# A change to a kernel

A Trainium2 kernel in Tile for eight cores. Each change is traced through the code before it is run; then its result is given, and at the end why.

## The inputs

From the reference program:

~~~python
D_MODEL = 1024
BATCH = 1
SEQ = 256
DEPTH = 2
GROUP_HEADS = 4
HEAD_DIM = 64
GROUP_WIDTH = GROUP_HEADS * HEAD_DIM
N_GROUPS = 4
D_MIX = N_GROUPS * GROUP_WIDTH
BLOCK = 128
RET_CHUNK = 128
MLA_Q_RANK = 256
MLA_KV_RANK = 128
MLA_NOPE = 64
MLA_ROPE = 32
MLA_V = 64
ROPE_BASE = 10000.0
FORGET_BIAS_INIT = 4.0
PEER_HEADS = 8
PEER_KEYS = 128
PEER_EXPERTS = PEER_KEYS * PEER_KEYS
PEER_HALF = 128
PEER_QDIM = 2 * PEER_HALF
PEER_TOPK = 16
PEER_CHUNK = 128
EPS = 1e-6
IN_SPLITS = (GROUP_WIDTH,) * 4 + (GROUP_WIDTH,) * 3 + (GROUP_HEADS,) + (GROUP_WIDTH,) * 3 + (MLA_Q_RANK, MLA_KV_RANK, MLA_ROPE)
D_IN = sum(IN_SPLITS)
kernel_name = 'hybrid_ret_fox_sb_mla_peer'
_drawn_inputs = setup_float32
def setup_float32(seed: int = 0) -> dict:
    key = jax.random.key(0)
    ks = jax.random.split(key, 16)
    f32 = jnp.float32
    def normal(k, shape, scale):
        return jax.random.normal(k, shape, f32) * scale
    def gain(k, shape):
        return 1.0 + 0.02 * jax.random.normal(k, shape, f32)
    return {
        'x': normal(ks[0], (BATCH, SEQ, D_MODEL), 1.0),
        'norm_mix': gain(ks[1], (DEPTH, D_MODEL)),
        'w_in': normal(ks[2], (DEPTH, D_MODEL, D_IN), D_MODEL ** -0.5),
        'b_forget': FORGET_BIAS_INIT + 0.5 * jax.random.normal(ks[3], (DEPTH, GROUP_HEADS), f32),
        'norm_cq': gain(ks[4], (DEPTH, MLA_Q_RANK)),
        'norm_ckv': gain(ks[5], (DEPTH, MLA_KV_RANK)),
        'w_uq': normal(ks[6], (DEPTH, MLA_Q_RANK, GROUP_HEADS * (MLA_NOPE + MLA_ROPE)), MLA_Q_RANK ** -0.5),
        'w_ukv': normal(ks[7], (DEPTH, MLA_KV_RANK, GROUP_HEADS * (MLA_NOPE + MLA_V)), MLA_KV_RANK ** -0.5),
        'head_gain': gain(ks[8], (DEPTH, D_MIX)),
        'w_out': normal(ks[9], (DEPTH, D_MIX, D_MODEL), D_MIX ** -0.5),
        'norm_ffn': gain(ks[10], (DEPTH, D_MODEL)),
        'w_query': normal(ks[11], (DEPTH, D_MODEL, PEER_HEADS * PEER_QDIM), D_MODEL ** -0.5),
        'sub_keys': normal(ks[12], (DEPTH, PEER_HEADS, 2, PEER_KEYS, PEER_HALF), PEER_HALF ** -0.5),
        'expert_u': normal(ks[13], (DEPTH, PEER_EXPERTS, D_MODEL), D_MODEL ** -0.5),
        'expert_v': normal(ks[14], (DEPTH, PEER_EXPERTS, D_MODEL), PEER_HEADS ** -0.5),
        'norm_final': gain(ks[15], (D_MODEL,)),
    }
def setup_float32(seed=0):
    import zlib
    import numpy as np
    out = dict(_drawn_inputs(seed))
    spreads = {}
    factors = {'norm_cq': 3.09, 'norm_final': 2.886}
    for name, (base, spread) in spreads.items():
        noise = np.random.default_rng([zlib.crc32(name.encode()), seed]).standard_normal(out[name].shape)
        drawn = base * np.exp(spread * noise) if base else spread * noise
        out[name] = __import__('jax').numpy.asarray(drawn.astype(out[name].dtype))
    for name, factor in factors.items():
        out[name] = (out[name] * factor).astype(out[name].dtype)
    return out
def setup_inputs():
    return {k: jnp.asarray(v).astype(jnp.bfloat16) for k, v in setup_float32(0).items()}
~~~

## The kernel

This version passes the check below. Parts that the changes do not touch are left out, as marked.

~~~python
import numpy as np
import ml_dtypes
import concourse.bass as bass
from concourse import mybir
from concourse.kernels.custom_comms.mesh import tile_mesh_allgather_device, tile_mesh_alltoall_device
BF = mybir.dt.bfloat16
F32 = mybir.dt.float32
F16 = mybir.dt.float16
I32 = mybir.dt.int32
ACT = mybir.ActivationFunctionType
OP = mybir.AluOpType
AX = mybir.AxisListType
RG = [list(range(8))]
ALL = ("core_a", "core_b", "hbm")
HD4 = ("core_a", "core_b")
EPS = 1e-6
BIG = -1e30
NC_ = 54
RQ, RK, RV, RGT, FQ, FK, FV, FF, SQ, SK, SV, CQ, CKV, KR = (
    0, 256, 512, 768, 1024, 1280, 1536, 1792, 1796, 2052, 2308, 2564, 2820, 2948)
RECTS = [(0, 1, 16), (1, 2, 8), (2, 4, 5), (4, 8, 3), (8, 16, 1)]
def input_shard_spec():
# ... lines 23 to 34 left out
def _tables():
# ... lines 36 to 40 left out
    def rope_rows(inv):
        ang = (pos[None, :] * inv[:, None]).astype(f32)
        c, s = np.cos(ang), np.sin(ang)
        return np.concatenate([c, c, -s, s], 0)
# ... lines 45 to 58 left out
        st = np.where(rel > 0, 0.0, BIG).astype(f32).reshape(2, 128, 128).transpose(1, 0, 2).reshape(128, 256)
# ... lines 60 to 66 left out
    kp = np.arange(128)
# ... lines 68 to 81 left out
    iota = np.tile(np.arange(128, dtype=f32)[None, :], (128, 1))
    c_b = np.concatenate([ident, fa, fd, iota, uneg, np.tile(code[None, :], (128, 1)),
                          np.tile((code * 16384)[None, :], (128, 1))], 1).astype(ml_dtypes.bfloat16)
    return per_f, per_b, c_f.astype(f32), c_b
def kernel(tc, ins, outs):
    nc = tc.nc
    V, S, G, T, SY = nc.vector, nc.scalar, nc.gpsimd, nc.tensor, nc.sync
# ... lines 89 to 95 left out
    own = pid % 2
    E = mybir.EngineType
# ... lines 98 to 104 left out
    ):
        def ps(shape, dt=F32):
            return pp.tile(shape, dt, tag="ps", name="ps")
        turn = [0]
        def stream():
            turn[0] += 1
            return turn[0] % 4
        def gather(out, src):
            tile_mesh_allgather_device(tc, out, src, "R p f -> S p R f", replica_groups=RG, stream=stream())
        def exchange(out, src):
            tile_mesh_alltoall_device(tc, out, src, replica_groups=RG, stream=stream())
        def f1(name):
            return kp.tile([128, 256], F32, name=name, tag="f1", bufs=6)
        x_nat = kp.tile([128, 2, 1024], BF, name="x_nat", tag="b4", bufs=3)
        xsrc = ins["x"][0].rearrange("(b p) d -> p b d", p=128)
        cb = cp.tile([128, 640 + 2 * NC_], BF, name="cb")
        vr = cp.tile([8, 128], BF, name="vr")
        vrB = cp.tile([6, 128], BF, name="vrB")
        vrC = cp.tile([8, 128], BF, name="vrC")
# ... lines 124 to 130 left out
        bfg = cp.tile([1, 2], BF, name="bfg")
        pf = cp.tile([128, 512], F32, name="pf")
        decay, ropeQ, ropeQD = pf[:, 0:256], pf[:, 256:384], pf[:, 384:512]
        cf = cp.tile([128, 512], F32, name="cf")
        ropeK, ropeKD = cf[:, 0:256], cf[:, 256:512]
        pb = cp.tile([128, 528], BF, name="pb")
        maskb, strictT, sel = pb[:, 0:256], pb[:, 256:512], pb[:, 512:528]
        x_own = cp.tile([128, 2, 128], BF, name="x_own")
# ... lines 139 to 144 left out
        def gain_row(l, c):
            return lambda: SY.dma_start(vrC[4 + 2 * l + c:5 + 2 * l + c, :].rearrange("a (e d) -> a e d", e=2),
                                        ins["head_gain"][l:l + 1, :].rearrange("a (e f) -> a e f", e=4)[:, 2 * c:2 * c + 2, bass.ds(hd * 64, 64)])
        rows += [gain_row(l, c) for l in range(2) for c in range(2)]
        def load_tables():
            SY.dma_start(cf[:], d_cf[:, :])
            rows.pop(0)()
            SY.dma_start(pf[:], d_pf[bass.ds(pid, 1), :, :].rearrange("a p f -> (a p) f"))
            rows.pop(0)()
            SY.dma_start(pb[:], d_pb[bass.ds(pid, 1), :, :].rearrange("a p f -> (a p) f"))
            rows.pop(0)()
        def alloc_win():
            t = {}
            t["kA"] = wp.tile([128, 8, 128], BF, name="kA")
            t["kBC"] = wp.tile([128, 8, 128], BF, name="kBC")
            t["cD"] = wp.tile([128, 8, 416], BF, name="cD")
            t["v"] = wp.tile([128, 8, 256], BF, name="vw")
            t["qA"] = wp.tile([128, 8, 128], BF, name="qA")
            t["qBC"] = wp.tile([128, 8, 128], BF, name="qBC")
            t["misc"] = wp.tile([128, 8, 128], BF, name="miscw")
            t["ff"] = wp.tile([128, 8, 4], BF, name="ffw")
            t["uq"] = wp.tile([128, 2, 128], BF, name="uqw")
            t["ukv"] = wp.tile([128, 128], BF, name="ukvw")
# ... lines 168 to 170 left out
            def col(dst, base):
                return lambda: slow(SY.dma_start(dst, w[:, :, bass.ds(hd * 64 + base, 64)]))
            def misc():
                SY.dma_start(t["ff"][:], w[:, :, FF:FF + 4])
            def up():
                SY.dma_start(t["uq"][:, :, 0:96], ins["w_uq"][l].rearrange("(c p) f -> p c f", p=128))
                SY.dma_start(t["ukv"][:], ins["w_ukv"][l])
# ... lines 178 to 184 left out
        def rot_misc(t, eng):
            eng.memset(t["misc"][:, :, 0:64], 0.0)
            eng.tensor_copy(t["misc"][:, :, 64:96], t["cD"][:, :, 384:416])
            eng.tensor_copy(t["misc"][:, :, 96:112], t["cD"][:, :, 400:416])
            eng.tensor_copy(t["misc"][:, :, 112:128], t["cD"][:, :, 384:400])
            eng.tensor_copy(t["misc"][:, :, 0:1], t["ff"][:, :, bass.ds(hd, 1)])
        def rot_up(t, eng):
            eng.tensor_copy(t["uq"][:, :, 96:112], t["uq"][:, :, 80:96])
            eng.tensor_copy(t["uq"][:, :, 112:128], t["uq"][:, :, 64:80])
        def rot_qk(t, eng):
            for n in ("kA", "qA"):
                eng.tensor_copy(t[n][:, :, 64:96], t[n][:, :, 32:64])
                eng.tensor_copy(t[n][:, :, 96:128], t[n][:, :, 0:32])
        def load_wout(l):
            wo = wp.tile([128, 2, 4, 128], BF, name="wo")
            for ty in range(4):
                SY.dma_start(wo[64 * (ty % 2):64 * (ty % 2) + 64, ty // 2, :, :],
                             ins["w_out"][l, 256 * ty:256 * ty + 256, :].rearrange("(h d) c -> d h c", d=64))
            return wo
        def load_wq(l):
            wq = wp.tile([128, 8, 256], BF, name="wq")
            for c in range(2):
                slow(SY.dma_start(wq[:, 4 * c:4 * c + 4, :], ins["w_query"][l, 512 * c:512 * c + 512, :].rearrange("(k p) c -> p k c", p=128)))
            ky = wp.tile([128, 2, 128], BF, name="ky", bufs=2)
            SY.dma_start(ky[:], ins["sub_keys"][l, 0].rearrange("h n c -> n h c"))
            return wq, ky
        def make_keyT(ky):
            kt_ps = ps([128, 256], BF)
            for hf in range(2):
                T.transpose(kt_ps[:, hf * 128:hf * 128 + 128], ky[:, hf, :], ident)
            keyT = wp.tile([128, 256], F32, name="keyT", bufs=2)
            V.tensor_copy(keyT[:], kt_ps[:])
            return keyT
        chain = {"n": 0, "last": []}
        built, sumsq_at = [], []
        def slow(d):
            n = chain["n"]
            if n and len(chain["last"]) >= n:
                tc.add_manual_dep(d.ins, chain["last"][-n], mybir.DependencyInfo(
                    mybir.DependencyClass.Sync, mybir.DependencyReason.DATA), reason="prefetch pacing")
            chain["last"].append(d.ins.name)
            return d
        class Experts:
            def __init__(self, l, m0, k1):
                self.l, self.m0, self.k1, self.nd, self.nt, self.nv = l, m0, k1, 0, 0, 0
                self.uT = wp.tile([128, 8, 2048], BF, name="uT")
                self.v = wp.tile([128, 16, 1024], BF, name="vexp")
                step = 8 // (8 - k1) if k1 < 8 else 1
                self.groups = [(m, step, k1) for m in range(m0, 16, step)] if k1 < 8 else []
                self.groups += [(m, 1, 0) for m in range(m0)]
                self.order = list(range(m0, 16)) + list(range(m0))
            def u_flip(self):
                e0 = self.m0 * 128
                for k in range(self.k1):
                    SY.dma_start_transpose(self.uT[:, k, e0:], ins["expert_u"][self.l, e0:, k * 128:k * 128 + 128])
            def u_dma(self, n):
                for g in range(self.nd, min(len(self.groups), self.nd + n)):
                    m, c, k0 = self.groups[g]
                    slow(SY.dma_start(self.v[:, g, :].rearrange("p (a d) -> p a d", a=c),
                                      ins["expert_u"][self.l, m * 128:(m + c) * 128, k0 * 128:].rearrange("(a p) d -> p a d", p=128)))
                    self.nd = g + 1
            def u_tr(self, n, engines="H"):
                for g in range(self.nt, min(len(self.groups), self.nt + n)):
                    m, c, k0 = self.groups[g]
                    nk = 8 - k0
                    tp = ps([128, 8, 128], BF)
                    for a in range(c):
                        for k in range(nk):
                            T.transpose(tp[:, k * c + a, :], self.v[:, g, (a * nk + k) * 128:(a * nk + k + 1) * 128], ident)
                    dst = self.uT[:, k0:8, m * 128:(m + c) * 128]
                    src = tp[:].rearrange("p (k a) e -> p k (a e)", a=c)
                    h = nk // 2
                    if engines[g % len(engines)] == "A":
                        S.activation(dst, src, ACT.Copy)
                    else:
                        V.tensor_copy(dst[:, 0:h], src[:, 0:h])
                        S.activation(dst[:, h:nk], src[:, h:nk], ACT.Copy)
                    self.nt = g + 1
            def v_dma(self, n):
                for m in (list(range(len(self.groups), 16)) + list(range(len(self.groups))))[self.nv:self.nv + n]:
                    slow(SY.dma_start(self.v[:, m, :], ins["expert_v"][self.l, m * 128:m * 128 + 128, :]))
                self.nv = min(16, self.nv + n)
# ... lines 267 to 279 left out
        ones_b = cp.tile([128, 128], BF, name="ones_b")
        V.memset(ones_b[:], 1.0)
        ones_f = cp.tile([128, 128], F32, name="ones_f")
        V.memset(ones_f[:], 1.0)
        neg1_f = cp.tile([128, 128], F32, name="neg1_f")
        V.memset(neg1_f[:], -1.0)
        epst = cp.tile([128, 1], F32, name="epst")
        V.memset(epst[:], EPS)
        bfs = cp.tile([1, 2], F32, name="bfs")
        zcol = cp.tile([128, 4], F32, name="zcol")
        V.memset(zcol[:], 1.0)
        ident_h = cp.tile([128, 128], F16, name="ident_h")
        V.tensor_copy(ident_h[:], ident)
        ident_f = cp.tile([128, 128], F32, name="ident_f")
        V.tensor_copy(ident_f[:], ident)
        uneg = cp.tile([128, 128], F32, name="uneg")
        V.tensor_copy(uneg[:], uneg_b)
        iota_i = cp.tile([128, 128, 8], F16, name="iota_i")
        ix = cp.tile([128, 256], I32, name="ix")
        vec = cp.tile([128, 22], F32, name="vec")
        def rsq(out, ss, n, bias):
            S.activation(out, ss, ACT.Ln, bias=bias, scale=1.0 / n)
            S.activation(out, out, ACT.Exp, scale=-0.5)
        def ln_exp_tables():
            S.preload_act_table_set("natural_log_exp_and_others")
        def warm(n):
            p = ps([128, 256]) if n else None
            for _ in range(n):
                T.matmul(p[:], ident, cb[:, 0:256], start=True, stop=True)
        def send_ss(xres):
            sq = kp.tile([128, 256], BF, name="sqx")
            S.activation(sq[:], xres[:], ACT.Square)
            p = ps([128, 2])
            for b in range(2):
                T.matmul(p[:, b:b + 1], sq[:, b * 128:b * 128 + 128], ones_b[:, 0:1], start=True, stop=True)
            s2 = kp.tile([128, 2], F32, name="s2", bufs=2)
            r2 = kp.tile([128, 8, 2], F32, name="r2", bufs=2)
            V.tensor_copy(s2[:], p[:])
            gather(r2[:].bitcast(I32), s2[:].bitcast(I32))
            return r2
        def send_x(xres, snd):
            rcv = kp.tile([128, 8, 256], F16, name="rcv", tag="rcv", bufs=2)
            gather(rcv[:], snd[:])
            return rcv, send_ss(xres)
        def spread(ss, out):
            hl = kp.tile([128, 2, 2], BF, name="hl", bufs=2)
            V.tensor_copy(hl[:, 0], ss[:])
            V.tensor_tensor(hl[:, 1], ss[:], hl[:, 0], OP.subtract)
            p = ps([128, 2, 128])
            for b in range(2):
                for q in range(2):
                    T.matmul(p[:, b, :], hl[:, q, b:b + 1].to_broadcast([128, 128]), ident, start=(q == 0), stop=(q == 1))
            lr = f1("lnr")
            S.activation(lr[:], p[:].rearrange("p a b -> p (a b)"), ACT.Ln, bias=epst[:], scale=1.0 / 1024)
            S.activation(out, lr[:], ACT.Exp, scale=-0.5)
        def sumsq(r2):
            ss = kp.tile([128, 2], F32, name="ssx", bufs=2)
            sumsq_at.append(V.tensor_reduce(ss[:], r2[:].rearrange("p r b -> p b r"), AX.X, OP.add).ins.name)
            return ss
        class Projections:
            def __init__(self, w, X):
                self.w, self.X, self.b = w, X, {}
                self.p_ckv = ps([128, 256])
                self.p = pq.tile([128, 2, 256], F32, name="px")
            def run(self, p, wt, blocks):
                blocks = [b for b in blocks if b not in self.b.setdefault(id(p), [])]
                self.b[id(p)] += blocks
                for k in range(8):
                    if len(blocks) == 2:
                        T.matmul(p.rearrange("p (b t) -> p b t", b=2), wt[:, k, :], self.X[:, :, k, :], start=(k == 0), stop=(k == 7))
                    else:
                        b = blocks[0]
                        T.matmul(p[:, b * 128:b * 128 + 128], wt[:, k, :], self.X[:, b, k, :], start=(k == 0), stop=(k == 7))
            def ckv(self, blocks=(0, 1)):
                self.a_ckv = getattr(self, "a_ckv", None) or self.p_ckv[:]
                self.run(self.a_ckv, self.w["cD"][:, :, 256:384], blocks)
            def misc(self, blocks=(0, 1)):
                self.a_misc = getattr(self, "a_misc", None) or self.p[:, 0]
                self.run(self.a_misc, self.w["misc"], blocks)
            def kbc(self, blocks=(0, 1)):
                self.a_kbc = getattr(self, "a_kbc", None) or self.p[:, 1]
                self.run(self.a_kbc, self.w["kBC"], blocks)
        def phase_a(l, X, ss, w, wo, xres, bg, pre=None):
            xq = kp.tile([128, 8, 128], F16, name="xq", tag="b2", bufs=4)
            V.tensor_copy(xq[:].unsqueeze(1), X[:, bass.ds(own, 1)])
            def projT(wt, rhs, n):
                p = ps([128, n])
                for k in range(8):
                    T.matmul(p[:], wt[:, k, :], rhs[:, k, :], start=(k == 0), stop=(k == 7))
                return p
            rrep = kp.tile([128, 256], F32, name="rrep")
            late = callable(ss)
            if not late:
                spread(ss, rrep[:])
            pre = pre or Projections(w, X)
            pre.ckv()
            p_ckv = pre.p_ckv
            p_cq = [projT(w["cD"][:, :, c * 128:c * 128 + 128], xq, 128) for c in range(2)]
            if late:
                ss = ss()
                spread(ss, rrep[:])
            rqrep = rrep[:, bass.ds(own * 128, 128)]
            ckv = kp.tile([128, 256], F16, name="ckv")
            V.tensor_tensor(ckv[:], p_ckv[:], rrep[:], OP.mult)
            sq = kp.tile([128, 256], F16, name="sq_kv")
            V.tensor_tensor(sq[:], ckv[:], ckv[:], OP.mult)
            cq = kp.tile([128, 2, 128], F16, name="cq")
            for c in range(2):
                V.tensor_tensor(cq[:, c, :], p_cq[c][:], rqrep, OP.mult)
            sqq = kp.tile([128, 2, 128], F16, name="sq_q")
            V.tensor_tensor(sqq[:], cq[:], cq[:], OP.mult)
            p_s = ps([128, 256])
            T.matmul(p_s[:], ones_b[:], sq[:], start=True, stop=True)
            rkv = f1("rkv")
            rsq(rkv[:], p_s[:], 128, epst[:])
            pre.misc()
            p_misc = pre.p[:, 0]
            p_sq = ps([128, 128])
            for c in range(2):
                T.matmul(p_sq[:], ones_b[:], sqq[:, c, :], start=(c == 0), stop=(c == 1))
            rcq = kp.tile([128, 128], F32, name="rcq")
            rsq(rcq[:], p_sq[:], 256, epst[:])
            r = kp.tile([128, 2], F32, name="rA")
            rsq(r[:], ss[:], 1024, epst[:])
            krs = f1("krs")
            G.tensor_tensor(krs[64:128, :], rrep[64:128, :], ropeKD[64:128, :], OP.mult)
            ropeQr = kp.tile([128, 128], F32, name="ropeQr")
            G.tensor_tensor(ropeQr[:], ropeQ, rqrep, OP.mult)
            ropeKr = f1("ropeKr")
            G.tensor_tensor(ropeKr[:], ropeK, rrep[:], OP.mult)
            bg(3)
            kD = kp.tile([128, 256], F16, name="kD")
            ckvn = kp.tile([128, 256], F16, name="ckvn")
            cqn = kp.tile([128, 2, 128], F16, name="cqn")
            V.scalar_tensor_tensor(ckvn[:], ckv[:], vec[:, 16 + l:17 + l], rkv[:], OP.mult, OP.mult)
            pre.kbc()
            p_kbc = pre.p[:, 1]
            ff = kp.tile([1, 3, 256], F32, name="ffrow", tag="ffrow")
            V.tensor_tensor(ff[:, 0, :], p_misc[0:1], rrep[0:1, :], OP.mult)
            for c in range(2):
                V.scalar_tensor_tensor(cqn[:, c, :], cq[:, c, :], vec[:, 12 + 2 * l + c:13 + 2 * l + c], rcq[:], OP.mult, OP.mult)
            p_kn = ps([64, 256])
            T.matmul(p_kn[:], w["ukv"][:, 0:64], ckvn[:], start=True, stop=True)
            S.activation(kD[0:64, :], p_kn[:], ACT.Copy)
            p_qbc = projT(w["qBC"], xq, 128)
            kBC = kp.tile([128, 256], F16, name="kBCa")
            V.tensor_tensor(kBC[:], p_kbc, rrep[:], OP.mult)
            V.tensor_tensor(kD[64:128, :], p_misc[64:128], krs[64:128, :], OP.mult)
            p_uq = ps([128, 128])
            for c in range(2):
                T.matmul(p_uq[:], w["uq"][:, c, :], cqn[:, c, :], start=(c == 0), stop=(c == 1))
            S.activation(ff[:, 1, :], ff[:, 0, :], ACT.Abs, bias=bfs[:, l:l + 1])
            S.activation(ff[:, 1, :], ff[:, 1, :], ACT.Exp, scale=-1.0)
            S.activation(ff[:, 1, :], ff[:, 1, :], ACT.Ln, bias=1.0)
            qBC = kp.tile([128, 128], F16, name="qBCa")
            V.scalar_tensor_tensor(qBC[:], p_qbc[:], 0.125, rqrep, OP.mult, OP.mult)
            qDp = kp.tile([128, 128], F16, name="qDp")
# ... lines 437 to 439 left out
            for b in range(2):
                T.matmul(zc[:, b, :], kBC[64:128, b * 128:b * 128 + 128], qBC[64:128, :], start=False, stop=False, skip_group_check=True)
            zf = zc[:].rearrange("p a b -> p (a b)")
            p_fd = ps([128, 128])
            T.matmul(p_fd[:], fold_d, qDp[:], start=True, stop=True)
            qD = kp.tile([128, 128], F16, name="qDa")
            S.activation(qD[:], p_fd[:], ACT.Copy)
            p_qa = projT(w["qA"], xq, 128)
            ab = f1("c_ab")
            S.activation(ab[:], zf, ACT.Abs)
            S.activation(ab[:], ab[:], ACT.Exp, scale=-1.0)
            S.activation(ab[:], ab[:], ACT.Ln, bias=1.0)
            V.tensor_scalar(ff[:, 2, :], ff[:, 0, :], bfs[:, l:l + 1], 0.0, OP.add, OP.min)
            V.tensor_tensor_scan(ff[:, 0, :], ff[:, 1, :], ff[:, 2, :], 0.0, OP.add, OP.subtract)
            sd = ps([128, 256])
            T.matmul(sd[:], ident, maskb, start=True, stop=False)
            T.matmul(sd[:], qD[:], kD[:], start=False, stop=True)
            st = kp.tile([128, 20], F32, name="st")
            V.tensor_reduce(st[:, 2:3], sd[:], AX.X, OP.max, negate=True)
            spl = f1("c_sp")
            V.scalar_tensor_tensor(spl[:], zf, 0.0, ab[:], OP.max, OP.add)
            qAp = kp.tile([128, 128], F16, name="qAp")
            V.tensor_tensor(qAp[:], p_qa[:], ropeQr[:], OP.mult)
            vv = kp.tile([128, 2, 192], F16, name="vv")
            def value(b):
                p = ps([128, 192])
                for k in range(8):
                    T.matmul(p[:], X[:, b, k, :], w["v"][:, k, 0:192], start=(k == 0), stop=(k == 7))
                return p
            bg(4)
            p_fa = ps([128, 128])
            bg(5)
            sb = ps([128, 256])
            T.matmul(sb[:], ident, maskb, start=True, stop=False)
            T.matmul(sb[:], qBC[0:64, :], kBC[0:64, :], start=False, stop=False)
            T.matmul(sb[:], ones_f[0:1, :], ff[:, 0, :], start=False, stop=True)
            p_ka = ps([128, 256])
            for k in range(8):
                T.matmul(p_ka[:].rearrange("p (b t) -> p b t", b=2), w["kA"][:, k, :], X[:, :, k, :], start=(k == 0), stop=(k == 7))
# ... lines 479 to 481 left out
            wc = kp.tile([128, 256], F16, name="c_w")
            V.tensor_reduce(st[:, 1:2], sb[:], AX.X, OP.max, negate=True)
            T.matmul(p_fa[:], fold_a, qAp[:], start=True, stop=True)
            pv = [value(0)]
            p_g = ps([128, 64])
            for k in range(8):
                T.matmul(p_g[:], xq[:, k, :], w["v"][:, k, 192:256], start=(k == 0), stop=(k == 7))
            eD = kp.tile([128, 256], F16, name="sm_e", bufs=2)
            S.activation(eD[:], sd[:], ACT.Exp, bias=st[:, 2:3], accum_out=zcol[:, 3:4])
            eB = kp.tile([128, 256], F16, name="sm_e", bufs=2)
            S.activation(eB[:], sb[:], ACT.Exp, bias=st[:, 1:2], accum_out=zcol[:, 1:2])
            qA = kp.tile([128, 128], F16, name="qAa")
            S.activation(qA[:], p_fa[:], ACT.Copy)
            S.activation(wc[:], zf, ACT.Exp)
            rq = kp.tile([128, 1], F32, name="rq")
            V.tensor_copy(rq[:], r[:, bass.ds(own, 1)])
            kA = kp.tile([128, 256], F16, name="kAa")
            V.tensor_tensor(kA[:], p_ka[:], ropeKr[:], OP.mult)
            sa = ps([128, 2, 128])
            for b in range(2):
                T.matmul(sa[:, b, :], kA[:, b * 128:b * 128 + 128], qA[:], start=True, stop=True)
            def tr_e(e):
                tp = ps([128, 2, 128], F16)
                for b in range(2):
                    T.transpose(tp[:, b, :], e[:, b * 128:b * 128 + 128], ident_h[:])
                eT = kp.tile([128, 2, 128], F16, name="sm_eT", bufs=2)
                V.tensor_copy(eT[:], tp[:])
                return eT
            g = kp.tile([128, 4, 64], F32, name="gate", tag="f1", bufs=6)
            V.tensor_scalar(g[:, 0, :], p_g[:], rq[:], None, OP.mult)
            V.tensor_scalar(g[:, 1, :], g[:, 0, :], -80.0, None, OP.max)
            S.activation(g[:, 2, :], g[:, 1, :], ACT.Exp, scale=-1.0)
            eDT = tr_e(eD)
            bg(6)
            pv.append(value(1))
            wa = kp.tile([128, 256], F16, name="a_w")
            V.tensor_tensor(wa[:], sa[:].rearrange("p a b -> p (a b)"), decay, OP.mult)
            S.activation(vv[:, 0, :], pv[0][:], ACT.Copy, scale=r[:, 0:1])
            S.activation(vv[:, 1, :], pv[1][:], ACT.Copy, scale=r[:, 1:2])
            eBT = tr_e(eB)
            p_vd = ps([128, 2, 64])
            for b in range(2):
                T.matmul(p_vd[:, b, :], ckvn[:, b * 128:b * 128 + 128], w["ukv"][:, 64:128], start=True, stop=True)
            vD = kp.tile([128, 2, 64], F16, name="vD")
            S.activation(vD[:], p_vd[:], ACT.Copy)
            O1 = ps([128, 2, 64])
            O2 = ps([128, 2, 64])
            for b in range(2):
# ... lines 530 to 535 left out
            O_a = kp.tile([128, 64], F32, name="O_a")
            V.tensor_reduce(st[:, 3:4], O1[:, 0, :], AX.X, OP.add)
            for b in range(2):
                T.matmul(O2[:, 1, :], eDT[:, b, :], vD[:, b, :], start=(b == 0), stop=(b == 1))
            for b in range(2):
                T.matmul(O2[:, 0, :], eBT[:, b, :], vv[:, b, 64:128], start=(b == 0), stop=(b == 1))
            S.activation(osq[:, 128:192], O1[:, 1, :], ACT.Square, accum_out=st[:, 10:11])
            V.tensor_scalar(st[:, 3:4], st[:, 3:4], 1.0 / 64, None, OP.mult)
            V.tensor_scalar(O_a[:], O1[:, 0, :], st[:, 3:4], None, OP.subtract)
            V.tensor_scalar(g[:, 2, :], g[:, 2, :], 1.0, None, OP.add)
            V.reciprocal(g[:, 3, :], g[:, 2, :])
            V.tensor_tensor(g[:, 3, :], g[:, 3, :], g[:, 0, :], OP.mult)
            bg(1)
            S.activation(osq[:, 192:256], O2[:, 1, :], ACT.Square, accum_out=st[:, 11:12])
            S.activation(osq[:, 64:128], O2[:, 0, :], ACT.Square, accum_out=st[:, 9:10])
            S.activation(osq[:, 0:64], O_a[:], ACT.Square, accum_out=st[:, 8:9])
            V.tensor_tensor(st[:, 8:12], st[:, 8:12], st[:, 12:16], OP.add)
            V.tensor_tensor(O_a[:], O_a[:], g[:, 3, :], OP.mult)
            rsq(st[:, 4:8], st[:, 8:12], 64, 0.0)
            y = kp.tile([128, 4, 64], F16, name="y")
# ... lines 556 to 562 left out
            ysnd = kp.tile([128, 256], F16, name="ysnd")
# ... lines 564 to 569 left out
            yall = kp.tile([128, 8, 256], F16, name="yall", tag="b4", bufs=3)
            gather(yall[:], ysnd[:])
            bg(2)
            xgn = f1("xgn")
            V.tensor_scalar(xgn[:], xres[:], vec[:, 9 + l:10 + l], None, OP.mult)
            warm(16 if l else 0)
# ... lines 576 to 582 left out
            snd = kp.tile([128, 256], F16, name="snd", bufs=2)
# ... lines 584 to 587 left out
        def phase_c(l, X, r2, wq, keyT, ex, xres, bg, ship):
            uT = ex.uT
            r = kp.tile([128, 2], F32, name="rC")
            bg(0)
            qT = kp.tile([128, 2, 256], F32, name="qT", tag="b2", bufs=4)
            sc = [None, None]
            def query(hf):
                p = ps([128, 256])
                for k in range(8):
                    T.matmul(p[:], wq[:, k, hf * 128:hf * 128 + 128], X[:, k, :], start=(k == 0), stop=(k == 7))
                S.activation(qT[:, hf, :], p[:], ACT.Copy)
            def scores(b):
                sc[b] = ps([128, 2, 128])
                for hf in range(2):
                    T.matmul(sc[b][:, hf, :], qT[:, hf, b * 128:b * 128 + 128], keyT[:, hf * 128:hf * 128 + 128], start=True, stop=True)
# ... lines 603 to 606 left out
            rrep = kp.tile([128, 256], F16, name="rrb")
# ... lines 608 to 611 left out
            hn = kp.tile([128, 8, 256], F16, name="hn", tag="b4", bufs=3)
            act = kp.tile([128, 16, 256], F16, name="act")
            def mm1(m, h=None):
                h = h or hn
                p = ps([128, 2, 256])
                for i in range(2):
                    for k in range(8):
                        T.matmul(p[:, i, :], uT[:, k, (m + i) * 128:(m + i) * 128 + 128], h[:, k, :], start=(k == 0), stop=(k == 7))
                return p
            def gelu(m, p):
                S.activation(act[:, m:m + 2, :], p[:], ACT.Gelu)
            s_i = kp.tile([128, 2, 2, 128], F32, name="s_i", tag="b2", bufs=4)
            s_r = kp.tile([128, 2, 2, 128], F32, name="s_r", tag="b2", bufs=4)
            top = kp.tile([128, 2, 2, 16], F32, name="top")
            tidx = kp.tile([128, 2, 2, 16], I32, name="tidx")
            tif = kp.tile([128, 2, 2, 16], F32, name="tif")
            cs = kp.tile([128, 2, NC_], F32, name="cs")
            ke = kp.tile([128, 2, NC_], F32, name="ke")
            best = kp.tile([128, 2, 16], F32, name="best")
            c2 = kp.tile([128, 2, NC_], F32, name="c2")
            gx = kp.tile([128, 2, NC_], F32, name="gx")
            kk = kp.tile([128, 2, 2, NC_], F32, name="kk")
            k2 = kp.tile([128, 2, 2, NC_], F32, name="k2")
            tk = kp.tile([128, 2, 2, 16], F32, name="tk")
            dc = kp.tile([128, 2, 16], F32, name="dc")
            ki = kp.tile([128, 2, 4, 16], I32, name="ki")
            zs = kp.tile([128, 4], F32, name="zs")
            lst = kp.tile([128, 2, 16, 3], F16, name="lst")
            lall = [None, None]
            def rects(eng, dst, src, b):
                o = 0
                for (a0, a1, nb) in RECTS:
                    na = a1 - a0
                    eng.tensor_tensor(
                        dst[:, b, o:o + na * nb].rearrange("p (a c) -> p a c", a=na),
                        src[:, b, 0, a0:a1].unsqueeze(2).to_broadcast([128, na, nb]),
                        src[:, b, 1, 0:nb].unsqueeze(1).to_broadcast([128, na, nb]), OP.add)
                    o += na * nb
            def first_a(b):
                V.scalar_tensor_tensor(s_i[:, b].rearrange("p b c -> p (b c)").bitcast(I32),
                                       sc[b][:].rearrange("p b c -> p (b c)").bitcast(I32), -128, ix[:], OP.bitwise_and, OP.bitwise_or)
                for hf in range(2):
                    V.max(top[:, b, hf, 0:8], s_i[:, b, hf, :])
# ... lines 655 to 667 left out
            def second_level(b):
                V.max(best[:, b, 0:8], cs[:, b, :])
                V.match_replace(c2[:, b, :], best[:, b, 0:8], cs[:, b, :], -3e38)
                V.max(best[:, b, 8:16], c2[:, b, :])
            def third_level(b):
# ... lines 673 to 691 left out
                lall[b] = kp.tile([128, 8, 48], F16, name="lall", bufs=2)
                gather(lall[b][:], lst[:, b].rearrange("p a c -> p (a c)"))
            gr = [None, None]
            def select(b):
                p = ps([128, 3, 16])
                lv = lall[b][:].rearrange("p h (k c) -> p (h k) c", c=3)
                for q in range(3):
                    T.matmul(p[:, q, :], lv[:, :, q], sel, start=True, stop=True)
                sl = kp.tile([128, 3, 16], F16, name="sl", bufs=2)
                V.tensor_copy(sl[:], p[:])
                return sl
            gsv = [None, None]
            def build_g(b, sl, t0):
                if t0 == 0:
                    gsv[b] = kp.tile([128, 8, 16, 16], F16, name="gs", tag="b4", bufs=3)
                gs = gsv[b]
                J = kp.tile([128, 128, 8], F16, name="J", bufs=2)
                A0 = kp.tile([128, 128, 8], F16, name="A0", bufs=1)
                A = kp.tile([128, 128, 8], F16, name="A", bufs=2)
                def bc(q):
                    return sl[:, q, t0:t0 + 8].unsqueeze(1).to_broadcast([128, 128, 8])
# ... lines 713 to 721 left out
                if t0 == 8:
                    gr[b] = kp.tile([128, 8, 256], F16, name="gr", bufs=2)
                    exchange(gr[b][:], gs[:].rearrange("p s i t -> p s (i t)"))
            def weigh(b):
                gv = gr[b][:].rearrange("p r (i t) -> p i r t", i=16)
                for m in (4, 8, 12, 0):
                    a = act[:, m:m + 4, b * 128:b * 128 + 128].rearrange("p i (r t) -> p i r t", r=8)
                    V.tensor_tensor(a, a, gv[:, m:m + 4], OP.mult)
            orc = [None, None]
            osum = [None, None]
            def mm2(b, hooks=()):
                osn = kp.tile([128, 1024], F16, name="osn", tag="b2", bufs=4)
# ... lines 734 to 743 left out
                orc[b] = kp.tile([128, 8, 128], F16, name="orc", tag="b2", bufs=4)
# ... lines 745 to 782 left out
            def rest():
                build_g(1, s1, 0)
                build_g(1, s1, 8)
                weigh(1)
# ... lines 787 to 792 left out
        X0 = kp.tile([128, 2, 8, 128], F16, name="X0", tag="b4", bufs=3)
        ss0 = kp.tile([128, 2], F32, name="ss0")
        junk = kp.tile([128, 1024], BF, name="junk", tag="b2", bufs=4)
# ... lines 796 to 815 left out
        ex = Experts(0, 4, 4)
# ... lines 817 to 825 left out
        xres = kp.tile([128, 256], F32, name="xres")
# ... lines 827 to 848 left out
        fo = kp.tile([128, 2, 8, 128], BF, name="fo", tag="b4", bufs=3)
        xT = cp.tile([128, 2, 128], F32, name="xT")
        grep = cp.tile([128, 128], F32, name="grep")
        def to_tokens():
            p = ps([128, 3, 128])
            for b in range(2):
                T.transpose(p[:, b, :], xres[:, b * 128:b * 128 + 128], ident_f[:])
            T.matmul(p[:, 2, :], vec[:, 11:12].to_broadcast([128, 128]), ident_f[:], start=True, stop=True)
            S.activation(xT[:], p[:, 0:2], ACT.Copy)
            S.activation(grep[:], p[:, 2], ACT.Copy)
        def finish(b, orc):
# ... lines 860 to 862 left out
            xs = kp.tile([128, 128], F32, name="xs", bufs=2)
            V.tensor_tensor(xs[:], p[:], xT[:, b], OP.add)
            sq = kp.tile([128, 128], F32, name="sqf", bufs=1)
            fs = kp.tile([128, 130], F16, name="fs", bufs=2)
            fr = kp.tile([128, 8, 130], F16, name="fr", tag="b2", bufs=4)
# ... lines 868 to 871 left out
        def write_out(b):
            fr = fin[b]
            ss = kp.tile([128, 1], F32, name="ssf", bufs=2)
            V.tensor_reduce(ss[:], fr[:, :, 128:130].bitcast(F32).rearrange("p r b -> p b r"), AX.X, OP.add)
            r = kp.tile([128, 1], F32, name="rF", bufs=2)
            rsq(r[:], ss[:], 1024, epst[:])
            V.tensor_scalar(fo[:, b], fr[:, :, 0:128], r[:, 0:1], None, OP.mult)
            SY.dma_start(outs[0][0, b * 128:b * 128 + 128, :], fo[:, b].rearrange("p k c -> p (k c)"))
        fin = [None, None]
        nxt = {}
# ... lines 882 to 885 left out
        def next_weights():
            nxt["w"] = alloc_win()
            for f in win_loads(1, nxt["w"]):
                f()
            nxt["wo"] = load_wout(1)
            nxt["wq"], nxt["ky"] = load_wq(1)
# ... lines 892 to 914 left out
        xnext = kp.tile([128, 2, 8, 128], F16, name="rcv", tag="rcv", bufs=2)
        snext = kp.tile([128, 2, 128], F16, name="snd", bufs=2)
        sqn = kp.tile([128, 256], BF, name="sqn")
        s2n = kp.tile([128, 2], F32, name="s2n")
        r2n = kp.tile([128, 8, 2], F32, name="r2n")
        def ship(b, orc):
# ... lines 921 to 923 left out
            c = slice(b * 128, b * 128 + 128)
            V.tensor_tensor(xres[:, c], p[:], xres[:, c], OP.add)
            V.scalar_tensor_tensor(snext[:, b], p[:], vec[:, 8:9], nxt["xg"][:, c], OP.mult, OP.add)
            gather(xnext[:, b], snext[:, b])
            S.activation(sqn[:, c], xres[:, c], ACT.Square)
            if b == 1:
                warm(2)
# ... lines 931 to 935 left out
        phase_c(0, rcv, r2, wq, keyT, ex, xres, bg_c0, ship)
        w, wo, wq = nxt["w"], nxt["wo"], nxt["wq"]
        chain["n"] = 3
        ex = Experts(1, 4, 8)
        ex.u_flip()
        ex.u_dma(4)
        ex.v_dma(6)
        warm(4)
        def bg_a1(n):
            if n == 2:
                ex.u_tr(2)
                nxt["keyT"] = make_keyT(nxt["ky"])
        snd = phase_a(1, xnext, lambda: sumsq(r2n), w, wo, xres, bg_a1, nxt["pre"])
        rcv, r2 = send_x(xres, snd)
        ex.u_tr(2)
        to_tokens()
        warm(1)
        def bg_c1(n):
            if n == 4:
                chain["last"] += [built[-1]] * chain["n"]
                ex.v_dma(16)
# ... lines 957 to 960 left out
~~~

## The check

Each version is built for the chip and then run in the instruction-level simulator with its race detector on. The run must end, and the outputs must be finite and agree with the reference within bounds. A version can fail by a data race, a semaphore race, a deadlock, NaN or inf, wrong values, a read of memory that it has not written, or a refusal by the build. The simulator fills memory that was never written with NaN and refuses most reads of bytes that still belong to an earlier tile. Tile gives a tile its slot at its first write; tiles of one tag take their slots in the order in which the code first writes them, while other ready work may be reordered; a deadlock over slots is found when the kernel is built.

## Change 1, to the kernel above

~~~diff
--- before.py
+++ after.py
@@ -359,9 +359,17 @@
             def kbc(self, blocks=(0, 1)):
                 self.a_kbc = getattr(self, "a_kbc", None) or self.p[:, 1]
                 self.run(self.a_kbc, self.w["kBC"], blocks)
+            def ahead(self, name, n):
+                p = ps([128, n])
+                for k in range(8):
+                    if name == "v":
+                        T.matmul(p[:], self.X[:, 0, k, :], self.w["v"][:, k, 0:n], start=(k == 0), stop=(k == 7))
+                    else:
+                        T.matmul(p[:], self.w[name][:, k, :], self.X[:, 0, k, :], start=(k == 0), stop=(k == 7))
+                self.b[name] = kp.tile([128, n], F16, name="ahead_" + name)
+                S.activation(self.b[name][:], p[:], ACT.Copy)
         def phase_a(l, X, ss, w, wo, xres, bg, pre=None):
             xq = kp.tile([128, 8, 128], F16, name="xq", tag="b2", bufs=4)
-            V.tensor_copy(xq[:].unsqueeze(1), X[:, bass.ds(own, 1)])
             def projT(wt, rhs, n):
                 p = ps([128, n])
                 for k in range(8):
@@ -369,15 +377,41 @@
                 return p
             rrep = kp.tile([128, 256], F32, name="rrep")
             late = callable(ss)
-            if not late:
-                spread(ss, rrep[:])
             pre = pre or Projections(w, X)
-            pre.ckv()
             p_ckv = pre.p_ckv
-            p_cq = [projT(w["cD"][:, :, c * 128:c * 128 + 128], xq, 128) for c in range(2)]
+            r = kp.tile([128, 2], F32, name="rA")
             if late:
+                pre.ckv()
                 ss = ss()
                 spread(ss, rrep[:])
+                V.tensor_copy(xq[:].unsqueeze(1), X[:, bass.ds(own, 1)])
+                rsq(r[:], ss[:], 1024, epst[:])
+            else:
+                V.tensor_copy(xq[:].unsqueeze(1), X[:, bass.ds(own, 1)])
+                spread(ss, rrep[:])
+                pre.ckv()
+            p_cq = [projT(w["cD"][:, :, c * 128:c * 128 + 128], xq, 128) for c in range(2)]
+            def gate_proj():
+                p = ps([128, 64])
+                for k in range(8):
+                    T.matmul(p[:], xq[:, k, :], w["v"][:, k, 192:256], start=(k == 0), stop=(k == 7))
+                return p
+            def gate_in():
+                V.tensor_copy(rq[:], r[:, bass.ds(own, 1)])
+                V.tensor_scalar(g[:, 0, :], p_g[:], rq[:], None, OP.mult)
+                V.tensor_scalar(g[:, 1, :], g[:, 0, :], -80.0, None, OP.max)
+            def gate_out():
+                V.tensor_scalar(g[:, 2, :], g[:, 2, :], 1.0, None, OP.add)
+                V.reciprocal(g[:, 3, :], g[:, 2, :])
+                V.tensor_tensor(g[:, 3, :], g[:, 3, :], g[:, 0, :], OP.mult)
+            g = kp.tile([128, 4, 64], F32, name="gate")
+            rq = kp.tile([128, 1], F32, name="rq")
+            qBC = kp.tile([128, 128], F16, name="qBCa")
+            qAp = kp.tile([128, 128], F16, name="qAp")
+            ropeQr = kp.tile([128, 128], F32, name="ropeQr")
+            ropeKr = f1("ropeKr")
+            vv = kp.tile([128, 2, 192], F16, name="vv")
+            kA = kp.tile([128, 256], F16, name="kAa")
             rqrep = rrep[:, bass.ds(own * 128, 128)]
             ckv = kp.tile([128, 256], F16, name="ckv")
             V.tensor_tensor(ckv[:], p_ckv[:], rrep[:], OP.mult)
@@ -388,6 +422,14 @@
                 V.tensor_tensor(cq[:, c, :], p_cq[c][:], rqrep, OP.mult)
             sqq = kp.tile([128, 2, 128], F16, name="sq_q")
             V.tensor_tensor(sqq[:], cq[:], cq[:], OP.mult)
+            G.tensor_tensor(ropeQr[:], ropeQ, rqrep, OP.mult)
+            if late:
+                p_qbc = projT(w["qBC"], xq, 128)
+                p_g = gate_proj()
+                p_qa = projT(w["qA"], xq, 128)
+                V.scalar_tensor_tensor(qBC[:], p_qbc[:], 0.125, rqrep, OP.mult, OP.mult)
+                gate_in()
+                V.tensor_tensor(qAp[:], p_qa[:], ropeQr[:], OP.mult)
             p_s = ps([128, 256])
             T.matmul(p_s[:], ones_b[:], sq[:], start=True, stop=True)
             rkv = f1("rkv")
@@ -399,14 +441,16 @@
                 T.matmul(p_sq[:], ones_b[:], sqq[:, c, :], start=(c == 0), stop=(c == 1))
             rcq = kp.tile([128, 128], F32, name="rcq")
             rsq(rcq[:], p_sq[:], 256, epst[:])
-            r = kp.tile([128, 2], F32, name="rA")
-            rsq(r[:], ss[:], 1024, epst[:])
+            if late:
+                S.activation(g[:, 2, :], g[:, 1, :], ACT.Exp, scale=-1.0)
+            else:
+                rsq(r[:], ss[:], 1024, epst[:])
             krs = f1("krs")
             G.tensor_tensor(krs[64:128, :], rrep[64:128, :], ropeKD[64:128, :], OP.mult)
-            ropeQr = kp.tile([128, 128], F32, name="ropeQr")
-            G.tensor_tensor(ropeQr[:], ropeQ, rqrep, OP.mult)
-            ropeKr = f1("ropeKr")
             G.tensor_tensor(ropeKr[:], ropeK, rrep[:], OP.mult)
+            if late:
+                G.tensor_tensor(kA[:, 0:128], pre.b["kA"][:], ropeKr[:, 0:128], OP.mult)
+                G.tensor_scalar(vv[:, 0, :], pre.b["v"][:], r[:, 0:1], None, OP.mult)
             bg(3)
             kD = kp.tile([128, 256], F16, name="kD")
             ckvn = kp.tile([128, 256], F16, name="ckvn")
@@ -421,7 +465,8 @@
             p_kn = ps([64, 256])
             T.matmul(p_kn[:], w["ukv"][:, 0:64], ckvn[:], start=True, stop=True)
             S.activation(kD[0:64, :], p_kn[:], ACT.Copy)
-            p_qbc = projT(w["qBC"], xq, 128)
+            if not late:
+                p_qbc = projT(w["qBC"], xq, 128)
             kBC = kp.tile([128, 256], F16, name="kBCa")
             V.tensor_tensor(kBC[:], p_kbc, rrep[:], OP.mult)
             V.tensor_tensor(kD[64:128, :], p_misc[64:128], krs[64:128, :], OP.mult)
@@ -431,8 +476,8 @@
             S.activation(ff[:, 1, :], ff[:, 0, :], ACT.Abs, bias=bfs[:, l:l + 1])
             S.activation(ff[:, 1, :], ff[:, 1, :], ACT.Exp, scale=-1.0)
             S.activation(ff[:, 1, :], ff[:, 1, :], ACT.Ln, bias=1.0)
-            qBC = kp.tile([128, 128], F16, name="qBCa")
-            V.scalar_tensor_tensor(qBC[:], p_qbc[:], 0.125, rqrep, OP.mult, OP.mult)
+            if not late:
+                V.scalar_tensor_tensor(qBC[:], p_qbc[:], 0.125, rqrep, OP.mult, OP.mult)
             qDp = kp.tile([128, 128], F16, name="qDp")
             V.scalar_tensor_tensor(qDp[:], p_uq[:], 96.0 ** -0.5, ropeQD, OP.mult, OP.mult)
             zc = ps([128, 2, 128])
@@ -444,7 +489,8 @@
             T.matmul(p_fd[:], fold_d, qDp[:], start=True, stop=True)
             qD = kp.tile([128, 128], F16, name="qDa")
             S.activation(qD[:], p_fd[:], ACT.Copy)
-            p_qa = projT(w["qA"], xq, 128)
+            if not late:
+                p_qa = projT(w["qA"], xq, 128)
             ab = f1("c_ab")
             S.activation(ab[:], zf, ACT.Abs)
             S.activation(ab[:], ab[:], ACT.Exp, scale=-1.0)
@@ -458,9 +504,8 @@
             V.tensor_reduce(st[:, 2:3], sd[:], AX.X, OP.max, negate=True)
             spl = f1("c_sp")
             V.scalar_tensor_tensor(spl[:], zf, 0.0, ab[:], OP.max, OP.add)
-            qAp = kp.tile([128, 128], F16, name="qAp")
-            V.tensor_tensor(qAp[:], p_qa[:], ropeQr[:], OP.mult)
-            vv = kp.tile([128, 2, 192], F16, name="vv")
+            if not late:
+                V.tensor_tensor(qAp[:], p_qa[:], ropeQr[:], OP.mult)
             def value(b):
                 p = ps([128, 192])
                 for k in range(8):
@@ -475,17 +520,19 @@
             T.matmul(sb[:], ones_f[0:1, :], ff[:, 0, :], start=False, stop=True)
             p_ka = ps([128, 256])
             for k in range(8):
-                T.matmul(p_ka[:].rearrange("p (b t) -> p b t", b=2), w["kA"][:, k, :], X[:, :, k, :], start=(k == 0), stop=(k == 7))
+                if late:
+                    T.matmul(p_ka[:, 128:256], w["kA"][:, k, :], X[:, 1, k, :], start=(k == 0), stop=(k == 7))
+                else:
+                    T.matmul(p_ka[:].rearrange("p (b t) -> p b t", b=2), w["kA"][:, k, :], X[:, :, k, :], start=(k == 0), stop=(k == 7))
             T.matmul(zc[:, 1, :], uneg[:], spl[:, 128:256], start=False, stop=False, skip_group_check=True)
             T.matmul(zc[:, 0, :], neg1_f[:], spl[:, 128:256], start=False, stop=False, skip_group_check=True)
             T.matmul(zc[:, 0, :], uneg[:], spl[:, 0:128], start=False, stop=True, skip_group_check=True)
             wc = kp.tile([128, 256], F16, name="c_w")
             V.tensor_reduce(st[:, 1:2], sb[:], AX.X, OP.max, negate=True)
             T.matmul(p_fa[:], fold_a, qAp[:], start=True, stop=True)
-            pv = [value(0)]
-            p_g = ps([128, 64])
-            for k in range(8):
-                T.matmul(p_g[:], xq[:, k, :], w["v"][:, k, 192:256], start=(k == 0), stop=(k == 7))
+            pv = [None if late else value(0)]
+            if not late:
+                p_g = gate_proj()
             eD = kp.tile([128, 256], F16, name="sm_e", bufs=2)
             S.activation(eD[:], sd[:], ACT.Exp, bias=st[:, 2:3], accum_out=zcol[:, 3:4])
             eB = kp.tile([128, 256], F16, name="sm_e", bufs=2)
@@ -493,10 +540,10 @@
             qA = kp.tile([128, 128], F16, name="qAa")
             S.activation(qA[:], p_fa[:], ACT.Copy)
             S.activation(wc[:], zf, ACT.Exp)
-            rq = kp.tile([128, 1], F32, name="rq")
-            V.tensor_copy(rq[:], r[:, bass.ds(own, 1)])
-            kA = kp.tile([128, 256], F16, name="kAa")
-            V.tensor_tensor(kA[:], p_ka[:], ropeKr[:], OP.mult)
+            c0 = 128 if late else 0
+            V.tensor_tensor(kA[:, c0:], p_ka[:, c0:], ropeKr[:, c0:], OP.mult)
+            if late:
+                gate_out()
             sa = ps([128, 2, 128])
             for b in range(2):
                 T.matmul(sa[:, b, :], kA[:, b * 128:b * 128 + 128], qA[:], start=True, stop=True)
@@ -507,18 +554,20 @@
                 eT = kp.tile([128, 2, 128], F16, name="sm_eT", bufs=2)
                 V.tensor_copy(eT[:], tp[:])
                 return eT
-            g = kp.tile([128, 4, 64], F32, name="gate", tag="f1", bufs=6)
-            V.tensor_scalar(g[:, 0, :], p_g[:], rq[:], None, OP.mult)
-            V.tensor_scalar(g[:, 1, :], g[:, 0, :], -80.0, None, OP.max)
-            S.activation(g[:, 2, :], g[:, 1, :], ACT.Exp, scale=-1.0)
+            if not late:
+                gate_in()
+                S.activation(g[:, 2, :], g[:, 1, :], ACT.Exp, scale=-1.0)
             eDT = tr_e(eD)
             bg(6)
             pv.append(value(1))
             wa = kp.tile([128, 256], F16, name="a_w")
             V.tensor_tensor(wa[:], sa[:].rearrange("p a b -> p (a b)"), decay, OP.mult)
-            S.activation(vv[:, 0, :], pv[0][:], ACT.Copy, scale=r[:, 0:1])
+            if not late:
+                S.activation(vv[:, 0, :], pv[0][:], ACT.Copy, scale=r[:, 0:1])
             S.activation(vv[:, 1, :], pv[1][:], ACT.Copy, scale=r[:, 1:2])
             eBT = tr_e(eB)
+            if not late:
+                gate_out()
             p_vd = ps([128, 2, 64])
             for b in range(2):
                 T.matmul(p_vd[:, b, :], ckvn[:, b * 128:b * 128 + 128], w["ukv"][:, 64:128], start=True, stop=True)
@@ -540,11 +589,7 @@
             for b in range(2):
                 T.matmul(O2[:, 0, :], eBT[:, b, :], vv[:, b, 64:128], start=(b == 0), stop=(b == 1))
             S.activation(osq[:, 128:192], O1[:, 1, :], ACT.Square, accum_out=st[:, 10:11])
-            V.tensor_scalar(st[:, 3:4], st[:, 3:4], 1.0 / 64, None, OP.mult)
-            V.tensor_scalar(O_a[:], O1[:, 0, :], st[:, 3:4], None, OP.subtract)
-            V.tensor_scalar(g[:, 2, :], g[:, 2, :], 1.0, None, OP.add)
-            V.reciprocal(g[:, 3, :], g[:, 2, :])
-            V.tensor_tensor(g[:, 3, :], g[:, 3, :], g[:, 0, :], OP.mult)
+            V.scalar_tensor_tensor(O_a[:], st[:, 3:4].to_broadcast([128, 64]), -1.0 / 64, O1[:, 0, :], OP.mult, OP.add)
             bg(1)
             S.activation(osq[:, 192:256], O2[:, 1, :], ACT.Square, accum_out=st[:, 11:12])
             S.activation(osq[:, 64:128], O2[:, 0, :], ACT.Square, accum_out=st[:, 9:10])
@@ -572,7 +617,7 @@
             bg(2)
             xgn = f1("xgn")
             V.tensor_scalar(xgn[:], xres[:], vec[:, 9 + l:10 + l], None, OP.mult)
-            warm(16 if l else 0)
+            warm(12 if l else 0)
             p = ps([128, 2, 128])
             n = 0
             for c in range(2):
@@ -927,20 +972,19 @@
             gather(xnext[:, b], snext[:, b])
             S.activation(sqn[:, c], xres[:, c], ACT.Square)
             if b == 1:
-                warm(2)
+                nxt["pre"].ahead("kA", 128)
                 p = ps([128, 2])
                 for q in range(2):
                     T.matmul(p[:, q:q + 1], sqn[:, q * 128:q * 128 + 128], ones_b[:, 0:1], start=True, stop=True)
                 V.tensor_copy(s2n[:], p[:])
                 gather(r2n[:].bitcast(I32), s2n[:].bitcast(I32))
+                nxt["pre"].ahead("v", 192)
         phase_c(0, rcv, r2, wq, keyT, ex, xres, bg_c0, ship)
         w, wo, wq = nxt["w"], nxt["wo"], nxt["wq"]
         chain["n"] = 3
         ex = Experts(1, 4, 8)
         ex.u_flip()
         ex.u_dma(4)
-        ex.v_dma(6)
-        warm(4)
         def bg_a1(n):
             if n == 2:
                 ex.u_tr(2)
~~~

### Trace

1. The diff in order.
 - `Projections.ahead` is new: a `ps` tile, eight matmuls on block 0 of `X`, and an F16 tile `ahead_kA` [128,128] or `ahead_v` [128,192].
 - The `phase_a` head moves the `xq` copy, `spread`, `pre.ckv` and `p_cq`, and moves `rsq(r)` earlier when `late`. It adds the closures `gate_proj`, `gate_in` and `gate_out`. The tiles `g`, `rq`, `qBC`, `qAp`, `ropeQr`, `ropeKr`, `vv` and `kA` are named there, and `g` leaves tag `f1`.
 - After `sqq`, the late layer gets `p_qbc`, `p_g`, `p_qa` and their readers; the gate's Exp follows `rcq`.
 - GpSimd writes `kA[:, 0:128]` and `vv[:, 0, :]` from the ahead tiles.
 - The later copies of these operations become `if not late`. `p_ka` is half-written when late, and `c0` selects the half.
 - `gate_out` moves; `O_a` becomes one instruction.
 - `warm(16)` becomes `warm(12)`. `ship` swaps `warm(2)` for `ahead("kA")` and adds `ahead("v")`. `ex.v_dma(6)` and `warm(4)` go.

2. Do the ahead products equal what they replace? `ahead("kA", 128)` computes `self.w["kA"][:, k, :]` against `self.X[:, 0, k, :]` for k = 0..7, giving features by 128 tokens. The old `p_ka` viewed as (b t) put block 0 in columns 0:128, so the shape and meaning agree. `ahead("v", 192)` has block 0 as the stationary operand and `w["v"][:, k, 0:192]` moving, which is `value(0)`. Outputs are 512 and 768 bytes per partition, inside one 2 KiB bank. `start` is set at k = 0 only.

3. Who writes the ahead inputs first? Block 0 of `xnext` is written by `gather(xnext[:, b], snext[:, b])` in the b = 0 call; `ahead` runs in the b = 1 call. Assuming the usual order 0 then 1 (the calls are in left-out lines), Tile's dependency tracking makes the matmul wait for that gather. The creation of `nxt["pre"]` and the layer-1 `rot_qk` are also left out. No printed line after `phase_c(0, ...)` makes either, and `phase_a(1, ..., nxt["pre"])` needs both, so both occur by the end of phase C. Whether they come before the b = 1 call is not printed.

4. Does the second ahead tile displace the first? Pool tags follow the given name: `t["kA"]` and `t["qA"]` are subscript targets kept apart only by `name=`. `ahead_kA` and `ahead_v` are therefore two tags, each used once. `self.b` also holds lists keyed by `id(p)`, which are integers, so the string keys cannot collide.

5. Late PSUM order: could `ps` slots form a cycle? The first writes run `p_ckv`, spread's `p`, `p_cq` twice, `p_qbc`, `p_g`, `p_qa`, `p_s`. Their readers are ckv, Ln, cq, qBC, `gate_in` and qAp. None of these needs a later `ps` tile: they need `rrep`, `r`, `rq` and `ropeQr`, which come from spread, `rsq(r)` and GpSimd. If slots run out, `p_s` waits for readers that can finish. Later, at `p_fa`, the live tiles are `zc`, `sd`, `sb`, `p_ka` and `p_fa`, two fewer than before because `pv[0]` and `p_g` are gone. In `ship` each ahead bank is freed by one ScalarE copy.

6. Layer 0 (`late` false): the `xq` copy, spread, `pre.ckv` and `p_cq` come in the old order; `rsq(r)`, `p_qbc`, `p_qa`, `value(0)`, `gate_proj` and `gate_in` sit at their old places. `gate_out` now precedes `p_vd`, after Exp wrote `g[:, 2]`; its result is read only at `O_a` times `g[:, 3]`. That order holds.

7. Tag `f1` has six buffers. `ropeKr` is named early, but the slot goes at first write: lnr, rkv, krs, ropeKr, c_ab, c_sp, osq, then xgn. `g` formerly took a seventh turn. osq now takes the seventh, in the slot of lnr, whose reader is the Exp in `spread`, long done. Tag `b2`: `xq` is now first written after `spread`, which writes nothing in `b2`, so its order is unaffected.

8. Late values: is any byte read before its write? `ss = ss()` gives the sums, `rsq(r)` follows, then `gate_in` reads `r` and writes `g[:, 0]` and `g[:, 1]`. Exp writes `g[:, 2]`, and `gate_out` later makes `g[:, 3]`. `kA[:, 0:128]` is written by GpSimd after `ropeKr`; `kA[:, 128:]` comes from `p_ka[:, 128:256]`, exactly the half the matmuls wrote. `vv[:, 0]` comes from GpSimd and `vv[:, 1]` from `pv[1]`; `pv[0]` is None and its only reader is under `if not late`.

9. Engine legality. The two GpSimd operations read `pre.b[...]`, `ropeKr` and `r`, all SBUF. The Trainium skill's PSUM page bars GpSimd from PSUM, and `ahead` copies out through ScalarE first. The GpSimd product reads all start at partition 0, each core on its own partitions. The new `O_a` instruction has one SBUF broadcast input and one PSUM input, `O1[:, 0, :]`, and an immediate; the same page allows VectorE one PSUM tensor input.

10. Algebra of `O_a`: `st[:, 3:4]` holds the sum over 64, so sum times -1/64 plus O1 is O1 minus the mean. `st[:, 3:4]` now stays unscaled; a reader in left-out lines cannot be excluded, but no later printed use touches column 3. F16 rounding of the ahead products is the precision that `kA` and `vv` have anyway, and their scale is that of a projection by weights of std 1/32.

11. Does removing `ex.v_dma(6)` leave expert rows unloaded? `Experts(1, 4, 8)` has groups = 4 and the v order is 4..15, 0..3. Formerly nv was 6 and the later call took ten. Now nv = 0, and `ex.v_dma(16)` at n == 4 takes slice [0:16], all of it. Slots 0..3 are overwritten after `u_tr(2)` in `bg_a1` and `ex.u_tr(2)` after `send_x`, four groups in total. The first three DMAs depend on `built[-1]`, three entries having just been appended, as the seventh to ninth did before. All u groups are consumed before the overwrite, and Tile waits for those reads.

12. Space: `g` adds 1024 bytes, the ahead tiles 256 and 384, total 1664 per partition; the total cannot be formed. Table sets: Copy and Square are filler functions in every set, so `ahead` adds no wrong lookup.

13. Weighing: no fault follows from the printed lines. The riskiest new access is `ahead` reading `w["kA"]` and `xnext` block 0 inside `ship`. The gather in the b = 0 call covers the latter; the rotation and the creation of `nxt["pre"]` rest on left-out lines. A pass is forecast, with the remaining doubt on those lines and on space.

Verdict before the run: it passes the check (chance of passing: 83 in 100).

### Result

The version passed the check.

## Why change 1 passed

A near version deadlocked:

~~~text
concourse.bass_interp.DeadlockException: Deadlock detected!
Tile ahead_1451 (needed by I-1452, InstActivation from kernel.py::370) is waiting for a slot of tag 'ahead' (without tag= or offset=, a tile's tag is its name) of pool 'work' (bufs=1); all of that tag's slots are held by ahead_1430.
Tile ps_1548 (needed by I-1549, InstMatmult from kernel.py::376) is waiting for a slot of tag 'ps' (without tag= or offset=, a tile's tag is its name) of pool 'psum' (bufs=7); all of that tag's slots are held by ps_1377, ps_1442, ps_1483, ps_1494, ps_1503, ps_1530, ps_1539.
If the tiles on a line above must be live at the same time, raise bufs= for their tag or give some of them another tag.
[cut]
~~~

From that version to this one:

~~~diff
--- before.py
+++ after.py
@@ -367,5 +367,5 @@
                     else:
                         T.matmul(p[:], self.w[name][:, k, :], self.X[:, 0, k, :], start=(k == 0), stop=(k == 7))
-                self.b[name] = kp.tile([128, n], F16, name="ahead")
+                self.b[name] = kp.tile([128, n], F16, name="ahead_" + name)
                 S.activation(self.b[name][:], p[:], ACT.Copy)
         def phase_a(l, X, ss, w, wo, xres, bg, pre=None):
~~~

The easiest place to break is the pair of tiles made by `ahead`. `ahead("v", 192)` is written in `ship`, while the first result is read much later, by `G.tensor_tensor(kA[:, 0:128], pre.b["kA"][:], ...)` in `phase_a`. Both results must therefore be live together. The line `name="ahead_" + name` gives each its own tag, so neither waits for the other's slot.

The near version used `name="ahead"`. Its message states the rule: without `tag=` or `offset=`, a tile's tag is its name, and this pool has `bufs=1`. It shows `ahead_1451`, needed by an InstActivation (likely the `ahead` copy for "v"), waiting for the slot held by `ahead_1430` (likely "kA").

That copy is the reader that frees the second product's PSUM tile, so one of the seven held `ps` slots likely stays taken. A later matmul, whose tile `ps_1548` is likely one of the `projT` results, finds all seven held. The "kA" reader that would free the slot stands after those projections in the code. The message does not name every link between the held `ps` tiles and that reader, so the full cycle is likely rather than shown.

On a chip. No chip run of this version is shown, and a pass in the simulator leaves that open.

The trace in hindsight. The forecast was right. Step 4 decided it: two names, two tags, each used once, although step 13 named a different access as the riskiest.

Step 5 is false in "two fewer than before": when `p_fa` is first written, `value(0)` and `p_g` had not yet been written in the old order either, so the difference there is zero; it is two only after them.

Step 6 is slightly off in saying that `gate_in` sits at its old place in layer 0: its first line, the copy into `rq`, stood before the product that writes `kA` and now stands after it. The move is harmless, since `r` is written earlier and the printed reader of `rq` is the next line of `gate_in`.

Step 12's "Copy and Square are filler functions in every set" says more than the Trainium skill's ScalarE page, which names relu, copy, identity and abs, not Square. `ahead` uses only Copy.

Steps 3, 10 and 13 rested partly on left-out lines. The result settles, for this run, that `nxt["pre"]`, the rotated weights and block 0 were ready, that the kernel fits, and that the values agree.

To carry over. When a helper called more than once makes a tile in a one-buffer pool, check whether the earlier result is still unread at the next call; if it is, and that read waits for work that stands behind the new write, read it earlier or give the two different tags or more buffers.
